# A change to a kernel

A Trainium2 kernel in Tile. Each change is traced through the code before it is run; then its result is given, and at the end why.

## The inputs

From the reference program:

~~~python
D_MODEL = 1024
BATCH = 1
SEQ = 512
DEPTH = 1
A_HEADS = 8
A_LAT = 128
A_HEAD_DIM = 64
IDX_HEADS = 8
IDX_DIM = 64
TOPK_MAX = 256
B_HEADS = 8
B_KV_HEADS = 2
B_HEAD_DIM = 64
WINDOW = 128
BLOCK = 128
N_BUCKETS = 32
MAX_DISTANCE = 128
N_BIAS_HEADS = A_HEADS + B_HEADS
N_GROUPS = 4
EXPERTS_PER_GROUP = 8
N_EXPERTS = N_GROUPS * EXPERTS_PER_GROUP
EXPERT_TOPK = 2
D_EXPERT = 256
ALPHA = (2 * DEPTH) ** 0.25
BETA = (8 * DEPTH) ** -0.25
LN_EPS = 1e-5
RMS_EPS = 1e-6
IN_WIDTHS = (A_HEADS * A_LAT, A_LAT, IDX_HEADS * IDX_DIM, IDX_DIM, IDX_HEADS,
             B_HEADS * B_HEAD_DIM, B_KV_HEADS * B_HEAD_DIM, B_KV_HEADS * B_HEAD_DIM, D_MODEL, D_MODEL)
IN_WIDTH = (A_HEADS * A_LAT + A_LAT + IDX_HEADS * IDX_DIM + IDX_DIM + IDX_HEADS
            + B_HEADS * B_HEAD_DIM + 2 * B_KV_HEADS * B_HEAD_DIM + 2 * D_MODEL)
kernel_name = "hybrid_dsa_swa_sink_hmoe_deepnorm"
_drawn_inputs = setup_inputs
def setup_inputs(seed: int = 0) -> dict:
    key = jax.random.key(seed)
    ks = jax.random.split(key, 20)
    f32 = jnp.float32
    def nrm(k, shape, scale):
        return jax.random.normal(k, shape, f32) * scale
    a_width = A_HEADS * A_HEAD_DIM
    b_width = B_HEADS * B_HEAD_DIM
    return {
        "x": nrm(ks[0], (BATCH, SEQ, D_MODEL), 1.0),
        "w_in": nrm(ks[1], (DEPTH, D_MODEL, IN_WIDTH), D_MODEL ** -0.5),
        "kv_norm_g": 1.0 + nrm(ks[2], (DEPTH, A_LAT), 0.02),
        "w_uv": nrm(ks[3], (DEPTH, A_HEADS, A_LAT, A_HEAD_DIM), A_LAT ** -0.5),
        "w_branch_a": nrm(ks[4], (DEPTH, a_width, D_MODEL), a_width ** -0.5),
        "sinks": nrm(ks[5], (DEPTH, B_HEADS), 0.5),
        "w_branch_b": nrm(ks[6], (DEPTH, b_width, D_MODEL), b_width ** -0.5),
        "w_out": nrm(ks[7], (DEPTH, D_MODEL, D_MODEL), BETA * D_MODEL ** -0.5),
        "rel_bias": nrm(ks[8], (N_BUCKETS, N_BIAS_HEADS), 0.5),
        "ln1_g": 1.0 + nrm(ks[9], (DEPTH, D_MODEL), 0.02),
        "ln1_b": nrm(ks[10], (DEPTH, D_MODEL), 0.02),
        "w_group": nrm(ks[11], (DEPTH, D_MODEL, N_GROUPS), D_MODEL ** -0.5),
        "b_group": nrm(ks[12], (DEPTH, N_GROUPS), 0.01),
        "w_router": nrm(ks[13], (DEPTH, D_MODEL, N_EXPERTS), D_MODEL ** -0.5),
        "b_router": nrm(ks[14], (DEPTH, N_EXPERTS), 0.01),
        "w_gate": nrm(ks[15], (DEPTH, N_EXPERTS, D_MODEL, D_EXPERT), D_MODEL ** -0.5),
        "w_up": nrm(ks[16], (DEPTH, N_EXPERTS, D_MODEL, D_EXPERT), D_MODEL ** -0.5),
        "w_down": nrm(ks[17], (DEPTH, N_EXPERTS, D_EXPERT, D_MODEL), BETA * D_EXPERT ** -0.5),
        "ln2_g": 1.0 + nrm(ks[18], (DEPTH, D_MODEL), 0.02),
        "ln2_b": nrm(ks[19], (DEPTH, D_MODEL), 0.02),
    }
def setup_inputs(seed=0):
    import zlib
    import numpy as np
    out = dict(_drawn_inputs(seed))
    spreads = {}
    factors = {'kv_norm_g': 8.0,
     'sinks': 161.165,
     'b_group': 18.506,
     'b_router': 23.113,
     'ln2_g': 24.559,
     'ln2_b': 24.033,
     'w_branch_b': 3.843}
    for name, (base, spread) in spreads.items():
        noise = np.random.default_rng([zlib.crc32(name.encode()), seed]).standard_normal(out[name].shape)
        drawn = base * np.exp(spread * noise) if base else spread * noise
        out[name] = __import__('jax').numpy.asarray(drawn.astype(out[name].dtype))
    for name, factor in factors.items():
        out[name] = (out[name] * factor).astype(out[name].dtype)
    return out
~~~

## The kernel

This version passes the check below. Parts that the changes do not touch are left out, as marked.

~~~python
import functools
import math
from contextlib import ExitStack
import concourse.bass as bass
import concourse.tile as tile
from concourse import mybir
from concourse.masks import make_identity
from concourse._compat import with_exitstack
F32 = mybir.dt.float32
F32R = mybir.dt.float32r
BF16 = mybir.dt.bfloat16
I32 = mybir.dt.int32
AF = mybir.ActivationFunctionType
ALU = mybir.AluOpType
AX = mybir.AxisListType
PSUM = bass.MemoryType.PSUM
DRAM = bass.MemoryType.DRAM
P = 128
D = 1024
T = 512
NB = 4
KC = 8
NE = 32
CAP = 64
NEG = -float(2.0 ** 100)
GONE = -3.0e38
ALPHA = 2.0 ** 0.25
LN_EPS = 1e-5
RMS_EPS = 1e-6
PAGES = 20
WARM = 14
OV_AT = 8
LOOP_AT = 15
PRE = [3, 6]
WO_PRE = {9: 8, 15: 16}
ORDER = ["k", "i0", "i1", "i2", "i3", "t0", "t1", "t2", "t3", "K", "b0", "g0", "b1", "g1", "b2", "g2", "b3", "g3",
         "q0", "q1", "q2", "q3", "g4", "q4", "g5", "q5", "g6", "q6", "g7", "q7"] + [f"g{i}" for i in range(8, 16)]
TILES = [n for n in ORDER if n[0] != "t"]
SWA_AT = "g3"
DSA_FILL = (1, 1)
@with_exitstack
def block_kernel(ctx: ExitStack, tc: tile.TileContext, xT, x, w_tm, w_in, w_uv, w_br, w_out, relb, oh,
                 kv_g, sinks, ln1_g, ln1_b, ln1_t, w_rt, b_rt, w_up, w_dn, ln2_g, ln2_b, out):
    nc = tc.nc
    const = ctx.enter_context(tc.tile_pool(name="const", bufs=1))
    dram = ctx.enter_context(tc.tile_pool(name="dram", bufs=1, space=DRAM))
    psum = ctx.enter_context(tc.tile_pool(name="psum", bufs=1, space=PSUM))
    small = ctx.enter_context(tc.tile_pool(name="small", bufs=4))
    pages = ctx.enter_context(tc.tile_pool(name="pages", bufs=1))
    def bank(tag, bufs):
        return psum.tile([P, 512], F32, name=tag, tag=tag, bufs=bufs)
    def mm_bank():
        return bank("mm", 2)
    def qk_bank():
        return bank("qk", 2)
    def tr_bank():
        return bank("tr", 2)
    def pv_bank():
        return bank("pv", 2)
    def page(dt, name):
        return pages.tile([P, 2048], dt, name=name, tag="pg", bufs=PAGES)
    def temp(dt, name, tag="ms"):
        return pages.tile([P, 512], dt, name=name, tag=tag, bufs={"ms": 4, "lg": 6, "pt": 6}[tag])
    def bcast(src, n):
        return bass.AP(tensor=src.tensor, offset=src.offset, ap=[[0, P], [1, n]])
    def split(raw, hi, lo):
        nc.scalar.activation(hi, raw, AF.Copy)
        nc.vector.tensor_sub(lo, raw, hi.bitcast(F32))
    def mm3(o, a, b, start, stop):
        nc.tensor.matmul(o, a[0], b[0], start=start, stop=False)
        nc.tensor.matmul(o, a[0], b[1], start=False, stop=False)
        nc.tensor.matmul(o, a[1], b[0], start=False, stop=stop)
    raws, tiles = {}, {}
    at = {"load": 0, "split": 0}
    def w_load_upto(n):
        while at["load"] < min(n, len(TILES) // 2):
            i = at["load"]
            raws[i] = page(F32, "wraw")
            if i == 0:
                nc.sync.dma_start(raws[i][:, 0:1024], w_in[i][:, 0:1024])
            else:
                nc.sync.dma_start(raws[i], w_in[i])
            at["load"] += 1
    def w_split_upto(n):
        while at["split"] < min(n, len(TILES)):
            i = at["split"]
            w_load_upto(i // 2 + 1)
            hl = page(F32R, "whl")
            split(raws[i // 2][:, (i % 2) * 1024:(i % 2 + 1) * 1024], hl[:, 0:1024], hl[:, 1024:2048])
            v = hl.rearrange("p (s k c) -> p s k c", s=2, k=KC)
            tiles[i] = (v[:, 0], v[:, 1])
            at["split"] += 1
# ... lines 93 to 118 left out
    def fill(n):
        for _ in range(n):
            done.add(next(steps, None))
    def need(name):
        while name not in done:
            fill(1)
    iot = const.tile([P, T], F32, name="iot")
    nc.gpsimd.iota(iot, pattern=[[1, T]], base=1, channel_multiplier=0, allow_small_or_imprecise_dtypes=True)
    part1 = const.tile([P, 1], F32, name="part1")
    nc.gpsimd.iota(part1, pattern=[[0, 1]], base=1, channel_multiplier=1, allow_small_or_imprecise_dtypes=True)
    before = const.tile([P, P], BF16, name="before")
    nc.vector.tensor_scalar(before, iot[:, 0:P], part1, None, op0=ALU.is_gt)
    ones = const.tile([P, P], BF16, name="ones")
    nc.vector.memset(ones, 1.0)
    rank4 = const.tile([P, 4], F32, name="rank4")
    nc.vector.tensor_scalar(rank4, iot[:, 0:4], -1.0, 5.0, op0=ALU.mult, op1=ALU.add)
    info = const.tile([P, NB, 16, 5], BF16, name="info")
# ... lines 136 to 138 left out
    ident = const.tile([P, P], F32, name="ident")
    make_identity(nc, ident)
    identr = const.tile([P, P], F32R, name="identr")
    nc.vector.tensor_copy(identr, ident)
    tri = const.tile([P, P], F32, name="tri")
    nc.gpsimd.memset(tri, 0.0)
    nc.gpsimd.affine_select(out=tri, in_=tri, pattern=[[-1, P]], compare_op=ALU.is_ge, fill=NEG, base=0,
                            channel_multiplier=1)
    warm = temp(BF16, "warm")
    nc.vector.memset(warm, 0.0)
    relx = small.tile([33, 16], F32, name="relx", bufs=1)
# ... lines 150 to 152 left out
    dra = dram.tile([8, 640], F32, name="dra")
    drb = dram.tile([8, 384], F32, name="drb")
    ska = dram.tile([8, P, 256], F32, name="ska")
    skb = dram.tile([8, P, 512], F32, name="skb")
# ... lines 157 to 178 left out
    kvg = const.tile([P, P], F32, name="kvg")
    nc.sync.dma_start(kvg, bcast(kv_g, P))
    snk = const.tile([P, 8], F32, name="snk")
    nc.sync.dma_start(snk, bcast(sinks, 8))
    tmraw = page(F32, "tmraw")
    nc.sync.dma_start(tmraw, w_tm)
    pgV = page(F32, "pgV")
    ckv = pgV[:, 0:512].rearrange("p (b c) -> p b c", b=NB)
    vb = pgV[:, 512:1024].rearrange("p (b c) -> p b c", b=NB)
    widx = const.tile([P, NB, 8], F32, name="widx")
    def stack_heads(src_ps, n, scale, h, dst):
        for s in range(2):
            t = dst[(2 * h + s) // 4][:, ((2 * h + s) % 4) * T:((2 * h + s) % 4) * T + n]
            src = src_ps[s * 64:(s + 1) * 64, :n]
            nc.scalar.activation(t[0:64], src, AF.Copy, scale=scale)
            nc.vector.scalar_tensor_tensor(t[64:128], src, scale, t[0:64].bitcast(F32), op0=ALU.mult,
                                           op1=ALU.subtract)
    def stack_keys(src, t, s):
        a, b = (slice(z * 64, (z + 1) * 64) for z in (s, 1 - s))
        nc.scalar.activation(t[a, 0], src, AF.Copy)
        nc.vector.tensor_sub(t[a, 1], src, t[a, 0].bitcast(F32))
        nc.sync.dma_start(t[b].bitcast(F32), t[a].bitcast(F32))
    pgA = page(F32R, "pgA")
    pgB = page(F32R, "pgB")
    kidx = pgA[:, 0:1024].rearrange("p (s t) -> p s t", s=2)
    ckvT = pgB[:, 0:1024].rearrange("p (s t) -> p s t", s=2)
    ckh = pgB[:, 1024:1536].rearrange("p (b c) -> p b c", b=NB)
    ckl = pgB[:, 1536:2048].rearrange("p (b c) -> p b c", b=NB)
    msk = {3: pgA[:, 1024:1536], 2: pgA[:, 1536:1920], 1: const.tile([P, 256], F32R, name="msk1")}
    wT = temp(F32, "wT")
    tmh = page(F32R, "tmh")
    tml = page(F32R, "tml")
    tmhv = tmh.rearrange("p (k c) -> p k c", k=KC)
    tmlv = tml.rearrange("p (k c) -> p k c", k=KC)
    qs = [page(F32R, "qs") for _ in range(2)]
    raw_kv = temp(F32, "rawkv", "lg")
    ms4 = small.tile([P, NB], F32, name="ms4", bufs=1)
    def post_k(_, ps):
        stack_keys(ps[0:64], kidx, 0)
        nc.scalar.activation(wT[64:72], ps[64:72], AF.Copy, scale=8.0 ** -0.5)
    def post_t(b, ps):
        nc.scalar.activation(raw_kv[:, b * P:(b + 1) * P], ps[:, 0:128], AF.Copy)
        nc.scalar.activation(vb[:, b], ps[:, 128:256], AF.Copy)
        sq = small.tile([P, P], F32, name="sq", bufs=1)
        nc.scalar.activation(sq, raw_kv[:, b * P:(b + 1) * P], AF.Square, accum_out=ms4[:, b:b + 1])
    post["k"] = post_k
    post["i"] = lambda i, ps: stack_heads(ps, 384, 1.0, i, qs)
    post["t"] = post_t
    need("k")
    for a, n, h in ((0, 512, 0), (512, 128, 0), (640, 384, 8)):
        pr = qk_bank()
        nc.tensor.matmul(pr[0:8, 0:n], relx[:, h:h + 8], ohp[0:33, a:a + n], start=True, stop=True)
        nc.vector.tensor_copy(rows[0:8, a:a + n], pr[0:8, 0:n])
    nc.gpsimd.dma_start(dra, rows[0:8, 0:640])
    nc.gpsimd.dma_start(drb, rows[0:8, 640:1024])
    need("i0")
    tp = tr_bank()
    for b in range(NB):
        nc.tensor.transpose(tp[:, b * 8:b * 8 + 8], wT[64:72, b * P:(b + 1) * P], ident[64:72, 64:72])
    nc.vector.tensor_copy(widx, tp[:, 0:32].rearrange("p (b h) -> p b h", b=NB))
    pgS = page(F32, "pgS")
    score = {1: pgS[:, 0:256], 2: pgS[:, 256:640], 3: pgS[:, 640:1152]}
    def index_score(b, h):
        n = (b + 1) * P
# ... lines 243 to 247 left out
        nc.tensor.matmul(ps[:, :n], lh, kidx[:, 1, :n], start=False, stop=True)
        rl = temp(F32, "rl")
        nc.scalar.activation(rl[:, :n], ps[:, :n], AF.Relu, scale=0.125)
        if h == 0:
# ... lines 252 to 265 left out
    def topk_steps():
        for b in range(1, NB):
            acc = score[b]
            for r in range(16):
                mx = small.tile([P, 8], F32, name="mx8")
                nc.vector.max(out=mx, in_=acc)
                yield 1
                nc.vector.match_replace(out=acc, in_to_replace=mx, in_values=acc, imm_value=GONE)
                yield 1
            nc.vector.tensor_scalar(msk[b], acc, -2.0e38, NEG, op0=ALU.is_gt, op1=ALU.mult)
            yield 1
    tk = topk_steps()
    def topk(n):
        for _ in range(n):
            next(tk, 0)
    def spread(n, row, cols, sk):
        per = 2048 // n
        t = [page(F32, "bias") for _ in range(8 // per)]
        nc.scalar.dma_start(sk, bass.AP(tensor=row.tensor, offset=row.offset + P - 1,
                                        ap=[[cols, 8], [-1, P], [1, n]]))
        for j, pg in enumerate(t):
            nc.scalar.dma_start(pg.rearrange("p (h n) -> p h n", h=per),
                                sk[j * per:(j + 1) * per].rearrange("h p n -> p h n"))
        return [t[h // per][:, (h % per) * n:(h % per + 1) * n] for h in range(8)]
    tgs = []
    def post_g(i, ps):
        if i % 4 == 0:
            tgs.append(page(F32, "tg"))
        c = (i % 4) * T
        nc.scalar.activation(tgs[i // 4][:, c:c + T], ps, AF.Tanh, scale=0.5)
    kbs = []
    def post_K(_, ps):
        pgK = page(F32R, "pgK")
        for g in range(2):
            t = pgK[:, g * 1024:(g + 1) * 1024].rearrange("p (s t) -> p s t", s=2)
            stack_keys(ps[g * 64:(g + 1) * 64], t, g)
            kbs.append(t)
    qb = []
    def post_b(i, ps):
        if i % 2 == 0:
            qb.append(page(F32R, "qb"))
        stack_heads(ps, T, 0.125, i, qb)
# ... lines 308 to 312 left out
    for b in range(NB):
        nc.vector.scalar_tensor_tensor(ckv[:, b], raw_kv[:, b * P:(b + 1) * P], ms4[:, b:b + 1], kvg, op0=ALU.mult,
                                       op1=ALU.mult)
        topk(2)
    fill(4)
    tp = tr_bank()
    for b in range(NB):
        nc.tensor.transpose(tp[:, b * P:(b + 1) * P], ckv[:, b], ident)
    nc.scalar.activation(ckvT[:, 0], tp, AF.Copy)
    nc.vector.tensor_sub(ckvT[:, 1], tp, ckvT[:, 0].bitcast(F32))
    tb_bias = spread(256, drb, 384, ska)
    while SWA_AT not in done:
        fill(1)
        topk(1)
    ybh = page(F32R, "ybh").rearrange("p (i t) -> p i t", i=4)
    ybl = page(F32R, "ybl").rearrange("p (i t) -> p i t", i=4)
    def swa_logits(b):
        n = P if b == 0 else 2 * P
        per = 512 // n
        m8 = small.tile([P, 8], F32, name="m8")
        Ls = []
        for c in range(8 // per):
            psq = qk_bank()
            L = temp(F32, "Lb", "lg")
            for ii in range(per):
                h = c * per + ii
                o = psq[:, ii * n:(ii + 1) * n]
                lh = qb[h // 4][:, (h % 4) * T + b * P:(h % 4) * T + (b + 1) * P]
                ks = slice((b + 1) * P - n, (b + 1) * P)
                nc.tensor.matmul(o, lh, kbs[h // 4][:, 0, ks], start=True, stop=False)
                nc.tensor.matmul(o, lh, kbs[h // 4][:, 1, ks], start=False, stop=True)
            for ii in range(per):
                h = c * per + ii
                Ls.append(L[:, ii * n:(ii + 1) * n])
                nc.vector.tensor_tensor_reduce(Ls[h], psq[:, ii * n:(ii + 1) * n], tb_bias[h][:, 256 - n:], 1.0,
                                               snk[:, h:h + 1], ALU.add, ALU.max, m8[:, h:h + 1])
            fill(1)
            topk(1)
        return Ls, m8
    def swa_probs(b, Ls, m8):
        s8 = small.tile([P, 8], F32, name="s8a")
        nm = small.tile([P, 8], F32, name="nm")
        nc.vector.tensor_scalar(nm, m8, -1.0, None, op0=ALU.mult)
        se = small.tile([P, 8], F32, name="se")
        nc.vector.tensor_add(se, nm, snk)
        for h in range(8):
            nc.scalar.activation(Ls[h], Ls[h], AF.Exp, bias=nm[:, h:h + 1], accum_out=s8[:, h:h + 1])
        nc.scalar.activation(se, se, AF.Exp)
        nc.vector.tensor_add(s8, s8, se)
        nc.vector.reciprocal(s8, s8)
        for h in range(8):
            nc.scalar.activation(Ls[h], Ls[h], AF.Copy, scale=s8[:, h:h + 1])
    def swa_out(b, Ls):
        n = P if b == 0 else 2 * P
        py = pv_bank()
        parts = [(s, g) for s in range(n // P) for g in range(2)]
        pts = {}
        def turn(s, g):
            tp = tr_bank()
            for i in range(4):
                nc.tensor.transpose(tp[:, i * P:(i + 1) * P], Ls[g * 4 + i][:, s * P:(s + 1) * P], ident)
            pt = temp(F32, "ptb", "pt")
            if g == 0:
                nc.scalar.activation(pt, tp, AF.Copy)
            else:
                nc.vector.tensor_copy(pt, tp)
            pts[s, g] = pt
        turn(*parts[0])
        for x in range(len(parts)):
            if x + 1 < len(parts):
                turn(*parts[x + 1])
            fill(1)
# ... lines 385 to 393 left out
    def post_q(h, o):
        if h % 2 == 0:
            ql[h // 2] = page(F32R, "ql").rearrange("p (h s t) -> p h s t", h=2, s=2)
        t = ql[h // 2][:, h % 2]
        nc.scalar.activation(t[:, 0], o, AF.Copy, scale=sc)
        nc.vector.scalar_tensor_tensor(t[:, 1], o, sc, t[:, 0].bitcast(F32), op0=ALU.mult, op1=ALU.subtract)
    post["q"] = post_q
    lg = {0: swa_logits(0)}
    swa_probs(0, *lg[0])
    for b in range(NB):
        if b + 1 < NB:
            lg[b + 1] = swa_logits(b + 1)
            swa_probs(b + 1, *lg[b + 1])
        fill(1)
        topk(2)
        swa_out(b, lg.pop(b)[0])
    topk(200)
    ta_bias = spread(512, dra, 640, skb)
    yah = page(F32R, "yah").rearrange("p (i t) -> p i t", i=4)
    yal = page(F32R, "yal").rearrange("p (i t) -> p i t", i=4)
    split(ckv, ckh, ckl)
    def dsa_logits(h):
        t = ql[h // 2][:, h % 2]
        La, Lb_, Lc = (temp(F32, "La", "lg") for _ in range(3))
        Ls = {0: La[:, 0:128], 1: La[:, 128:384], 2: Lb_[:, 0:384], 3: Lc}
        m4 = small.tile([P, 4], F32, name="ma4")
        for b in range(NB):
            n = (b + 1) * P
            c0 = P if b == 1 else 0
            if b != 1:
                psq = qk_bank()
            o = psq[:, c0:c0 + n]
            tq = slice(b * P, (b + 1) * P)
            nc.tensor.matmul(o, t[:, 0, tq], ckvT[:, 0, :n], start=True, stop=False)
            nc.tensor.matmul(o, t[:, 0, tq], ckvT[:, 1, :n], start=False, stop=False)
            if b:
                nc.tensor.matmul(o, identr, msk[b], start=False, stop=False)
            nc.tensor.matmul(o, t[:, 1, tq], ckvT[:, 0, :n], start=False, stop=True)
            nc.vector.tensor_tensor_reduce(Ls[b], o, ta_bias[h][:, T - n:], 1.0, -3.0e38, ALU.add, ALU.max,
                                           m4[:, b:b + 1])
            if b:
                fill(DSA_FILL[0])
        s4 = small.tile([P, 4], F32, name="sa4")
        nm = small.tile([P, 4], F32, name="nma")
        nc.vector.tensor_scalar(nm, m4, -1.0, None, op0=ALU.mult)
        for b in range(NB):
            nc.scalar.activation(Ls[b], Ls[b], AF.Exp, bias=nm[:, b:b + 1], accum_out=s4[:, b:b + 1])
        nc.vector.reciprocal(s4, s4)
        for b in range(NB):
            if b < 2:
                nc.vector.tensor_scalar(Ls[b], Ls[b], s4[:, b:b + 1], None, op0=ALU.mult)
            else:
                nc.scalar.activation(Ls[b], Ls[b], AF.Copy, scale=s4[:, b:b + 1])
        return Ls
    wuv = pgV[:, 1024:1536].rearrange("p (h d) -> p h d", h=8)
    nc.scalar.dma_start(wuv, w_uv.rearrange("p (h d) -> p h d", h=8))
    oTs = {}
    def dsa_out(h, Ls):
        po = pv_bank()
        grps = ((0,), (1,), (2, 3))
        pts = {}
        def turn(g):
            tp = tr_bank()
            w = 0
            for s in g:
                for b in range(s, NB):
                    nc.tensor.transpose(tp[:, w:w + P], Ls[b][:, s * P:(s + 1) * P], ident)
                    w += P
            ph, pl = temp(F32R, "ptah", "pt"), temp(F32R, "ptal", "pt")
            nc.scalar.activation(ph[:, :w], tp[:, :w], AF.Copy)
            nc.vector.tensor_sub(pl[:, :w], tp[:, :w], ph[:, :w].bitcast(F32))
            pts[g] = (ph, pl)
        turn(grps[0])
        for x in range(3):
# ... lines 468 to 472 left out
            for s in grps[x]:
                n = (NB - s) * P
                mm3(po[:, s * P:], (ckh[:, s], ckl[:, s]), (ph[:, c:c + n], pl[:, c:c + n]), s == 0, s == 3)
                c += n
        oT = temp(F32, "oT")
        nc.scalar.activation(oT, po, AF.Copy)
        oTs[h] = oT
    def dsa_up(i):
        pu = pv_bank()
        for s in range(2):
            nc.tensor.matmul(pu[s * 64:(s + 1) * 64], wuv[:, 2 * i + s], oTs[2 * i + s], start=True, stop=True)
        nc.scalar.activation(yah[:, i], pu, AF.Copy)
        nc.vector.tensor_sub(yal[:, i], pu, yah[:, i].bitcast(F32))
    need("q0")
    lg = {0: dsa_logits(0)}
    for h in range(8):
        if h + 1 < 8:
            need(f"q{h + 1}")
            lg[h + 1] = dsa_logits(h + 1)
        if h and h % 2 == 0:
            dsa_up(h // 2 - 1)
        dsa_out(h, lg.pop(h))
    fill(2)
    dsa_up(3)
# ... lines 497 to 500 left out
    def br_prep(j):
        if j < 8:
            if j % 2 == 0:
                braws[j // 2] = page(F32, "braw")
                nc.sync.dma_start(braws[j // 2], w_br[j // 2])
            bhl = page(F32R, "bhl")
            split(braws[j // 2][:, (j % 2) * 1024:(j % 2 + 1) * 1024], bhl[:, 0:1024], bhl[:, 1024:2048])
            bhls[j] = bhl.rearrange("p (z s k c) -> p z s k c", z=2, s=2, k=4)
    woraw = {}
    def wo_load(i):
        woraw[i] = page(F32, "woraw")
        nc.sync.dma_start(woraw[i], w_out[i])
    def wo_prep(i):
        hi, lo = page(F32R, "woh"), page(F32R, "wol")
        raw = woraw.pop(i)
        for z in range(2):
            c = slice(z * 1024, (z + 1) * 1024)
            split(raw[:, c], hi[:, c], lo[:, c])
        for k in range(KC):
            wo[i, k] = (hi[:, k * 256:(k + 1) * 256], lo[:, k * 256:(k + 1) * 256])
# ... lines 521 to 525 left out
    def load_pieces(n):
        for e, q in pieces[loaded["n"]:n]:
            t = page(F32, "wexp")
            if q < 2:
                nc.sync.dma_start(t, w_up[e, q])
                ups.setdefault(e, []).append(t)
            else:
                nc.sync.dma_start(t, w_dn[e])
                dns[e] = t
        loaded["n"] = max(n, loaded["n"])
    sel = const.tile([P, NB, NE], BF16, name="sel")
    wts = const.tile([P, NB, NE], F32, name="wts")
    key = const.tile([P, NB, NE], F32, name="key")
    lgt = const.tile([P, NB, 36], F32, name="lgt")
    lgm = const.tile([P, NB, NE], F32, name="lgm")
    tops = const.tile([P, 2, NB], F32, name="tops")
    wrt = const.tile([P, KC, 36], F32, name="wrt")
    nc.sync.dma_start(wrt, w_rt.rearrange("p (k c) -> p k c", k=KC))
    ln1c = const.tile([P, 2, KC], F32, name="ln1c")
    nc.sync.dma_start(ln1c, ln1_t.rearrange("p (z k) -> p z k", z=2))
    cst = const.tile([P, 2, 36], F32, name="cst")
    def route_consts():
        brt = temp(F32, "brt")[:, 0:36]
        nc.sync.dma_start(brt, bcast(b_rt, 36))
        bw = temp(F32, "bw")[:, 0:KC * 36].rearrange("p (k c) -> p k c", k=KC)
        nc.vector.tensor_tensor(bw, wrt, ln1c[:, 1, :, None].to_broadcast([P, KC, 36]), ALU.mult)
        nc.vector.tensor_tensor(wrt, wrt, ln1c[:, 0, :, None].to_broadcast([P, KC, 36]), ALU.mult)
        one = temp(F32, "one")[:, 0:P]
        nc.vector.memset(one, 1.0)
        pc = qk_bank()
        for z, w_ in enumerate((wrt, bw)):
            for k in range(KC):
                nc.tensor.matmul(pc[:, z * 36:(z + 1) * 36], one, w_[:, k], start=(k == 0), stop=(k == KC - 1))
        nc.vector.tensor_copy(cst[:, 0], pc[:, 0:36])
        nc.vector.tensor_add(cst[:, 1], pc[:, 36:72], brt)
# ... lines 561 to 601 left out
    def stats(z, st, q):
        nc.vector.bn_stats(st[:, q], z[:, q * T:(q + 1) * T])
    def deviation(st, eps):
        mv = small.tile([P, 2], F32, name="mv")
        nc.vector.bn_aggr(mv, st)
        rs = small.tile([P, 1], F32, name="rs")
        nc.vector.tensor_scalar(rs, mv[:, 1:2], eps, None, op0=ALU.add)
        nc.scalar.activation(rs, rs, AF.Sqrt)
        nc.vector.reciprocal(rs, rs)
        return mv, rs
    def normalise(z, mv, rs):
        sh = small.tile([P, 1], F32, name="sh")
        nc.vector.scalar_tensor_tensor(sh, mv[:, 0:1], -1.0, rs, op0=ALU.mult, op1=ALU.mult)
        nc.scalar.activation(z, z, AF.Identity, scale=rs, bias=sh)
    def scale_shift(z, mv, rs, g, shared=False):
        for q in range(2):
            c = slice(q * T, (q + 1) * T)
            e = nc.gpsimd if shared and q else nc.vector
            if shared:
                e.tensor_mul(z[:, c], z[:, c], g[:, c])
                e.tensor_add(z[:, c], z[:, c], g[:, D + q * T:D + (q + 1) * T])
            else:
                e.scalar_tensor_tensor(z[:, c], z[:, c], mv[:, 0:1], g[:, c], op0=ALU.subtract, op1=ALU.mult)
                e.scalar_tensor_tensor(z[:, c], z[:, c], rs, g[:, D + q * T:D + (q + 1) * T], op0=ALU.mult,
                                       op1=ALU.add)
    plg = qk_bank()[:, 0:NB * 36].rearrange("p (b c) -> p b c", b=NB)
    xts = {}
    def router_turn(b, q):
        tp = tr_bank()
        for k in range(2):
            c = (q * 2 + k) * P
            nc.tensor.transpose(tp[:, k * P:(k + 1) * P], acc[b][:, c:c + P], ident)
        xt = temp(F32, "x1T")
        nc.scalar.activation(xt[:, 0:256], tp[:, 0:256], AF.Copy)
        xts[b, q] = xt
    def router_part(b, q):
        xt = xts.pop((b, q))
        for k in range(2):
            nc.tensor.matmul(plg[:, b], xt[:, k * P:(k + 1) * P], wrt[:, q * 2 + k],
                             start=(b == 0 and q == 0 and k == 0), stop=(q == 3 and k == 1), skip_group_check=True)
    def route(b, mv, rs):
        r = small.tile([P, 4], F32, name="rr", bufs=2)
        nc.vector.tensor_scalar(r[:, 0:1], mv[:, 0:1], -1.0, None, op0=ALU.mult)
        lg = lgt[:, b]
        nc.vector.scalar_tensor_tensor(lg, cst[:, 0], r[:, 0:1], plg[:, b], op0=ALU.mult, op1=ALU.add)
        nc.vector.scalar_tensor_tensor(lg, lg, rs, cst[:, 1], op0=ALU.mult, op1=ALU.add)
        gm = tops[:, 0, b:b + 1]
        nc.vector.tensor_reduce(gm, lg[:, 0:4], axis=AX.X, op=ALU.max)
        gv = small.tile([P, 4], F32, name="gv", bufs=2)
        nc.vector.scalar_tensor_tensor(gv, lg[:, 0:4], gm, rank4, op0=ALU.is_equal, op1=ALU.mult)
        nc.vector.tensor_reduce(r[:, 1:2], gv, axis=AX.X, op=ALU.max)
        nc.vector.tensor_scalar(gv, gv, r[:, 1:2], NEG, op0=ALU.is_lt, op1=ALU.mult)
        nc.vector.tensor_tensor(lgm[:, b].rearrange("p (g e) -> p g e", g=4),
                                lg[:, 4:36].rearrange("p (g e) -> p g e", g=4),
                                gv[:, :, None].to_broadcast([P, 4, 8]), ALU.add)
        mx = small.tile([P, 16], F32, name="mx16", bufs=2)
# ... lines 658 to 660 left out
        s32 = small.tile([P, NE], F32, name="s32", bufs=2)
# ... lines 662 to 664 left out
    def queue(b):
        pp = qk_bank()
        for bb in range(b):
            nc.tensor.matmul(pp[:, 0:NE], ones, sel[:, bb], start=(bb == 0), stop=False)
        nc.tensor.matmul(pp[:, 0:NE], before, sel[:, b], start=(b == 0), stop=True)
        nc.vector.scalar_tensor_tensor(key[:, b], pp[:, 0:NE], 1.0, sel[:, b], op0=ALU.add, op1=ALU.mult)
    def route_weights():
        eg = small.tile([P, NB, 4], F32, name="eg", bufs=1)
        nc.vector.tensor_tensor(eg, lgt[:, :, 0:4], tops[:, 0, :, None].to_broadcast([P, NB, 4]), ALU.subtract)
        nc.scalar.activation(eg, eg, AF.Exp)
        nc.vector.tensor_tensor(wts, lgm, tops[:, 1, :, None].to_broadcast([P, NB, NE]), ALU.subtract)
        nc.scalar.activation(wts, wts, AF.Exp)
        r = small.tile([P, 2, NB], F32, name="wr", bufs=1)
# ... lines 678 to 681 left out
        nc.vector.reciprocal(r[:, 0], r[:, 0])
        nc.vector.tensor_tensor(wts, wts, r[:, 0, :, None].to_broadcast([P, NB, NE]), ALU.mult)
        wp = small.tile([P, NB, 16], F32, name="wp", bufs=1)
        nc.vector.tensor_add(wp, wts[:, :, 0:16], wts[:, :, 16:32])
# ... lines 686 to 689 left out
    tok = const.tile([P, 16], F32, name="tok")
    wsl = const.tile([P, 16], F32, name="wsl")
    idx = const.tile([P, 16], I32, name="idx")
    def slots(i0, i1):
        pi = qk_bank()
        for i in range(i0, i1):
            G = temp(BF16, "G")[:, 0:T].rearrange("p (b s) -> p b s", b=NB)
            kv = key.rearrange("p b (s e) -> p b s e", s=2)[:, :, :, i:i + 1]
            nc.vector.tensor_tensor(G.rearrange("p b (s c) -> p b s c", s=2),
                                    iot[:, None, None, 0:CAP].to_broadcast([P, NB, 2, CAP]),
                                    kv.to_broadcast([P, NB, 2, CAP]), ALU.is_equal)
            for b in range(NB):
                nc.tensor.matmul(pi[:, i * 8:i * 8 + 5], G[:, b], info[:, b, i], start=(b == 0), stop=(b == NB - 1))
        v = small.tile([P, 16, 8], F32, name="sl", bufs=1)
# ... lines 704 to 710 left out
    x1d = dram.tile([T, D], F32, name="x1d")
    first = {0: [pv_bank(), pv_bank()]}
    def places_of(i, b):
        G = temp(F32, "G1")[:, 0:P]
        kv = key[:, b].rearrange("p (s e) -> p s e", s=2)[:, :, i:i + 1]
        nc.vector.tensor_tensor(G.rearrange("p (s c) -> p s c", s=2), iot[:, None, 0:CAP].to_broadcast([P, 2, CAP]),
                                kv.to_broadcast([P, 2, CAP]), ALU.is_equal)
        return G
    def first_gather(i, b):
        G = places_of(i, b)
        for k in range(KC):
            nc.tensor.matmul(first[i][k // 4][:, (k % 4) * P:(k % 4 + 1) * P], acc[b][:, k * P:(k + 1) * P], G,
                             start=(b == 0 and k % 4 == 0), stop=(b == NB - 1 and k % 4 == 3), skip_group_check=True)
    sts = [small.tile([P, 2, 6], F32, name="st") for _ in range(NB)]
    def normed(b):
        mv, rs = deviation(sts[b], LN_EPS)
        route(b, mv, rs)
        normalise(acc[b], mv, rs)
        scale_shift(acc[b], mv, rs, g1, True)
        nc.gpsimd.dma_start(x1d[b * P:(b + 1) * P], acc[b])
    units = [(q, b) for q in range(2) for b in range(NB)] + [(q, b) for b in range(NB) for q in (2, 3)]
    due = {}
    def later(n, f, *args):
        due.setdefault(n, []).append((f, args))
    for n in range(len(units) + 6):
        if n < len(units):
            q, b = units[n]
            if n in (4, 6):
# ... lines 739 to 757 left out
        for f, args in due.pop(n, ()):
            f(*args)
        if n == len(units) + 2:
            first[1] = [mm_bank(), mm_bank()]
            for b in range(3):
                first_gather(1, b)
    first_gather(1, 3)
    def gather(ix, m=P):
        pg = page(F32, "xg")
        nc.gpsimd.memset(pg[:, 0:D], 0.0)
        nc.gpsimd.indirect_dma_start(out=pg[0:m, 0:D], out_offset=None, in_=x1d[:, :],
                                     in_offset=bass.IndirectOffsetOnAxis(ap=ix, axis=0),
                                     bounds_check=T - 1, oob_is_err=False)
        return pg
    def evac_x(banks, o):
        r = []
        for q in range(2):
            c = o[:, q * T:(q + 1) * T]
            nc.scalar.activation(c, banks[q], AF.Copy)
            r += [c[:, k * P:(k + 1) * P] for k in range(4)]
        return r
    def transposed(pg):
        banks = []
        for q in range(2):
            tp = tr_bank()
            for k in range(4):
                c = (q * 4 + k) * P
                nc.tensor.transpose(tp[:, k * P:(k + 1) * P], pg[:, c:c + P], ident)
            banks.append(tp)
        return evac_x(banks, pg[:, D:2 * D])
    def run(parts, n):
        for _ in range(n):
            if parts:
                parts.pop(0)()
    def up_proj(xt, up, ph=None, parts=()):
        n = len(up)
        m = n * CAP
        ph = ph or mm_bank()
        for k in range(KC):
            for s in range(n):
                nc.tensor.matmul(ph[s * 64:(s + 1) * 64], xt[k][:, s * 64:(s + 1) * 64],
                                 up[s][k // 4][:, (k % 4) * T:(k % 4 + 1) * T], start=(k == 0), stop=(k == KC - 1))
            if k >= 2:
                run(parts, 1)
        h = temp(F32, "h")
        nc.scalar.activation(h[:m, 0:256], ph[:m, 0:256], AF.Silu)
        nc.vector.tensor_mul(h[:m, 0:256], h[:m, 0:256], ph[:m, 256:512])
        return h
    def turn_hidden(h, n, parts=()):
        m = n * CAP
        tp = tr_bank()
        for f in range(2):
            nc.tensor.transpose(tp[:, f * m:(f + 1) * m], h[:m, f * P:(f + 1) * P], ident[:m, :m])
        hT = temp(F32, "hT")
        nc.scalar.activation(hT[:, 0:2 * m], tp[:, 0:2 * m], AF.Copy)
        run(parts, KC)
        return hT
    def down_half(hT, dn, hf):
        m = len(dn) * CAP
        py = pv_bank()
        for f in range(2):
            for s in range(len(dn)):
                c = f * m + s * 64
                nc.tensor.matmul(py[s * 64:(s + 1) * 64], hT[:, c:c + 64],
                                 dn[s][:, f * D + hf * T:f * D + (hf + 1) * T], start=(f == 0), stop=(f == 1))
        return py[:m]
    def down_proj(h, dn, w_, parts=()):
        m = len(dn) * CAP
        hT = turn_hidden(h, len(dn), parts)
        r = []
        for hf in range(2):
            py = down_half(hT, dn, hf)
            yh_, yl_ = temp(F32R, "yh", ("lg", "pt")[hf]), temp(F32R, "yl", ("lg", "pt")[hf])
            nc.scalar.activation(yh_[:m], py, AF.Copy, scale=w_)
            nc.vector.scalar_tensor_tensor(yl_[:m], py, w_, yh_[:m].bitcast(F32), op0=ALU.mult, op1=ALU.subtract)
            r.append((yh_[:m], yl_[:m]))
        return r
    def places(tk_, m):
        ct = temp(F32R, "ct", "pt")
        nc.vector.tensor_scalar(ct[:m], iot[:m], tk_, None, op0=ALU.is_equal)
        return ct[:m]
    def combine(ct, y):
        def part(hf, b):
            pc = qk_bank()
            for z in range(2):
                nc.tensor.matmul(pc, ct[:, b * P:(b + 1) * P], y[hf][z], start=(z == 0), stop=(z == 1))
            a = acc[b][:, hf * T:(hf + 1) * T]
            nc.vector.tensor_add(a, a, pc)
        return [functools.partial(part, hf, b) for hf in range(2) for b in range(NB)]
    cnt = const.tile([P, NE], F32, name="cnt")
    ovt = const.tile([P, NE], F32, name="ovt")
    ovi = const.tile([P, NE], F32, name="ovi")
    ovk = const.tile([P, 4, NB], F32, name="ovk")
    novi = const.tile([P, 1], I32, name="novi")
    jc = const.tile([P, 1], F32, name="jc")
    tv = const.tile([P, NB, 2], F32, name="tv")
    for b in range(NB):
        nc.vector.tensor_scalar(tv[:, b, 0:1], part1, float(b * P), None, op0=ALU.add)
    nc.vector.memset(tv[:, :, 1:2], 1.0)
    nc.vector.memset(jc, 1.0)
    def overflow_tiles():
        pn = mm_bank()
        for b in range(NB):
            nc.tensor.matmul(pn[:, 0:NE], ones, sel[:, b], start=(b == 0), stop=(b == NB - 1))
        nc.vector.tensor_copy(cnt, pn[:, 0:NE])
        nc.vector.tensor_scalar(ovt, cnt, float(CAP), None, op0=ALU.is_gt)
        for m in range(2, T // CAP):
            nc.vector.scalar_tensor_tensor(ovt, cnt, float(m * CAP), ovt, op0=ALU.is_gt, op1=ALU.add)
        with nc.allow_low_precision("small whole numbers"):
            nc.vector.tensor_reduce(novi, ovt, axis=AX.X, op=ALU.add)
        o = small.tile([P, NE], F32, name="ov", bufs=1)
        nc.vector.memset(o, 1.0)
        nc.vector.tensor_tensor_scan(ovi, o, ovt, 0.0, op0=ALU.mult, op1=ALU.add)
        nc.vector.tensor_sub(o, ovi, ovt)
        nc.vector.tensor_scalar(o, o, float(CAP), -float(CAP), op0=ALU.mult, op1=ALU.add)
        g = small.tile([P, NB, NE], F32, name="ovg", bufs=1)
        nc.vector.tensor_tensor(g, key, o[:, None, :].to_broadcast([P, NB, NE]), ALU.add)
        nc.vector.scalar_tensor_tensor(g, key, float(CAP), g, op0=ALU.is_gt, op1=ALU.mult)
        nc.vector.tensor_reduce(ovk[:, 0], g, axis=AX.X, op=ALU.max)
        nc.vector.tensor_reduce(ovk[:, 1], g, axis=AX.X, op=ALU.add)
        nc.vector.tensor_sub(ovk[:, 1], ovk[:, 1], ovk[:, 0])
        w2 = small.tile([P, NB, NE], F32, name="ovw", bufs=1)
        for z in range(2):
            nc.vector.tensor_tensor(w2, g, ovk[:, z, :, None].to_broadcast([P, NB, NE]), ALU.is_equal)
            nc.vector.tensor_mul(w2, w2, wts)
            nc.vector.tensor_reduce(ovk[:, 2 + z], w2, axis=AX.X, op=ALU.add)
    def overflow_tile(j):
        o = small.tile([P, NE], F32, name="ov", bufs=1)
        nc.vector.tensor_scalar(o, ovi, j, None, op0=ALU.is_le)
        ef = small.tile([P, 1], F32, name="ef", bufs=1)
        nc.vector.tensor_reduce(ef, o, axis=AX.X, op=ALU.add)
        ei = small.tile([P, 1], I32, name="ei", bufs=1)
        nc.vector.tensor_scalar(ei, ef, float(NE - 1), None, op0=ALU.min)
        er = nc.values_load(ei[0:1, 0:1], engines=[mybir.EngineType.SP], min_val=0, max_val=NE - 1)
        jt = small.tile([P, 1], F32, name="jt", bufs=1)
        if isinstance(j, float):
            nc.vector.memset(jt, j * CAP)
        else:
            nc.vector.tensor_scalar(jt, j, float(CAP), None, op0=ALU.mult)
        kk = small.tile([P, 2, NB], F32, name="ovkk", bufs=1)
        nc.vector.tensor_scalar(kk, ovk[:, 0:2], jt, None, op0=ALU.subtract)
        og, ow = (temp(F32, "og").rearrange("p (z b c) -> p z b c", z=2, b=NB) for _ in range(2))
        nc.vector.tensor_tensor(og, iot[:, None, None, 0:CAP].to_broadcast([P, 2, NB, CAP]),
                                kk[:, :, :, None].to_broadcast([P, 2, NB, CAP]), ALU.is_equal)
        nc.vector.tensor_tensor(ow, og, ovk[:, 2:4, :, None].to_broadcast([P, 2, NB, CAP]), ALU.mult)
        so = small.tile([P, 3], F32, name="ovs", bufs=1)
        for c, m_ in enumerate((og, ow)):
            po = mm_bank()
            for b in range(NB):
                for z in range(2):
                    nc.tensor.matmul(po[0:CAP, 0:2], m_[:, z, b], tv[:, b], start=(b == 0 and z == 0),
                                     stop=(b == NB - 1 and z == 1))
            nc.vector.tensor_copy(so[0:CAP, c:c + 1], po[0:CAP, c:c + 1])
        nc.vector.tensor_scalar(so[0:CAP, 2:3], so[0:CAP, 0:1], 0.0, 4096.0, op0=ALU.is_equal, op1=ALU.mult)
        io = small.tile([P, 1], I32, name="ovi_", bufs=1)
        nc.vector.scalar_tensor_tensor(io[0:CAP], so[0:CAP, 0:1], -1.0, so[0:CAP, 2:3], op0=ALU.add, op1=ALU.add)
        pg = gather(io[0:CAP, 0:1], CAP)
        up = [page(F32, "wup") for _ in range(2)]
        dn = page(F32, "wdn")
        for q in range(2):
            nc.sync.dma_start(up[q], w_up[bass.ds(er, 1), q].rearrange("o p n -> (o p) n"))
        nc.sync.dma_start(dn, w_dn[bass.ds(er, 1)].rearrange("o p n -> (o p) n"))
        return pg, [up], [dn], so[0:CAP, 0:1], so[0:CAP, 1:2]
    xg0 = page(F32, "xg0")
    xt = {i: evac_x(first[i], xg0[:, i * D:(i + 1) * D]) for i in range(2)}
# ... lines 923 to 927 left out
    def stage(w):
        if w == "ov":
            jobs[w] = overflow_tile(0.0)
        else:
            pg = None
            load_pieces(6 * w + 6)
            if w >= 2:
                pg = gather(idx[:, w:w + 1])
            es = (w, w + 16)
            jobs[w] = (pg, [ups[e] for e in es], [dns[e] for e in es], tok[:, w:w + 1], wsl[:, w:w + 1])
    for w in work[:2]:
        stage(w)
    slots(2, 4)
    stage(work[2])
    late = []
    for n, w in enumerate(work):
        if n % 2 == 0 and 4 + n < 16:
            slots(4 + n, 6 + n)
        if n == 2:
            overflow_tiles()
        if n + 3 < len(work):
            stage(work[n + 3])
        if n + 3 == len(work):
            g2 = page(F32, "ln2")
            nc.sync.dma_start(g2[:, 0:D], bcast(ln2_g, D))
            nc.sync.dma_start(g2[:, D:2 * D], bcast(ln2_b, D))
        if w == LOOP_AT:
            nov = nc.values_load(novi[0:1, 0:1], min_val=0, max_val=15)
            with tc.For_i(1, nov, 1):
                pg, up, dn, tk_, w_ = overflow_tile(jc)
                y = down_proj(up_proj(transposed(pg), up), dn, w_)
                run(combine(places(tk_, CAP), y), 8)
                nc.vector.tensor_scalar(jc, jc, 1.0, None, op0=ALU.add)
        pg, up, dn, tk_, w_ = jobs.pop(w)
        h = up_proj(xt.pop(w), up, None if n else pv_bank(), late)
        if n + 1 < len(work):
            ct = places(tk_, len(up) * CAP)
            if work[n + 1] not in xt:
                xt[work[n + 1]] = transposed(jobs[work[n + 1]][0])
            late = combine(ct, down_proj(h, dn, w_, late))
    run(late, 8)
    zs = page(F32, "zs")
    pz = [qk_bank() for _ in range(2)]
    for b in range(NB):
        G = places_of(15, b)
        for hf in range(2):
            nc.tensor.matmul(pz[hf], G, acc[b][:, hf * T:(hf + 1) * T], start=(b == 0), stop=(b == NB - 1))
    for hf in range(2):
        nc.scalar.activation(zs[:, hf * T:(hf + 1) * T], pz[hf], AF.Copy)
    ins = small.tile([P, 2, NB, 2], F32, name="ins", bufs=1)
    k15 = key.rearrange("p b (s e) -> p b s e", s=2)[:, :, :, 15]
    nc.vector.tensor_scalar(ins[:, 0], k15, float(CAP), None, op0=ALU.is_le)
    nc.vector.scalar_tensor_tensor(ins[:, 0], k15, 0.0, ins[:, 0], op0=ALU.is_gt, op1=ALU.mult)
    nc.vector.tensor_reduce(ins[:, 1, :, 0], ins[:, 0], axis=AX.X, op=ALU.add)
    nc.vector.tensor_scalar(ins[:, 1, :, 1], tv[:, :, 0], -1.0, None, op0=ALU.add)
    idl = small.tile([P, NB], I32, name="idl", bufs=1)
    nc.vector.scalar_tensor_tensor(idl, ins[:, 1, :, 0], 4096.0, ins[:, 1, :, 1], op0=ALU.mult, op1=ALU.add)
    def store(rows, ix):
        nc.gpsimd.indirect_dma_start(out=out[:, :], out_offset=bass.IndirectOffsetOnAxis(ap=ix, axis=0), in_=rows,
                                     in_offset=None, bounds_check=T - 1, oob_is_err=False)
    def finish(z, ix, shared):
        st = small.tile([P, 2, 6], F32, name="st")
        for q in range(2):
            stats(z, st, q)
        mv, rs = deviation(st, LN_EPS / ALPHA ** 2)
        if shared:
            normalise(z, mv, rs)
        scale_shift(z, mv, rs, g2, shared)
        store(z, ix)
    hT = turn_hidden(h, 2)
    for hf in range(2):
        z = zs[:, hf * T:(hf + 1) * T]
        nc.vector.scalar_tensor_tensor(z, down_half(hT, dn, hf), w_, z, op0=ALU.mult, op1=ALU.add)
    for b in range(NB):
        finish(acc[b], idl[:, b:b + 1], True)
    finish(zs[:, 0:D], idx[:, 15:16], False)
def _buckets(dist):
    import numpy as np
    n = np.maximum(dist, 0)
    nf = np.maximum(n, 1).astype(np.float32)
    large = 16 + (np.log(nf / np.float32(16)) / np.float32(math.log(8.0)) * np.float32(16)).astype(np.int32)
    return np.where(n < 16, n, np.minimum(large, 31))
def _layout(i):
    import numpy as np
# ... lines 1012 to 1017 left out
    def cols(a, n):
        return w[:, a:a + n]
    r["w_tm"] = c(np.concatenate([cols(1024, P), cols(2376, P)], 1).reshape(KC, P, 256)
                  .transpose(1, 0, 2)).reshape(P, KC * 256)
    at = {"i": 1152, "b": 1736, "q": 0, "K": 2248}
    def tile_cols(n):
        if n == "k":
            return np.concatenate([cols(1664, 64)] + [cols(1728, 8)] * 8, 1)
        j = int(n[1:] or 0)
        return cols(2504 + j % 2 * D + j // 2 * P, P) if n[0] == "g" else cols(at[n[0]] + j * P, P)
    tl = [tile_cols(n) for n in TILES]
    tl = np.stack(tl).reshape(17, 2, KC, P, P)
# ... lines 1030 to 1052 left out
    r["b_rt"] = c(np.concatenate([i["b_group"][0], i["b_router"][0]]))
    up = np.stack([i["w_gate"][0], i["w_up"][0]], 2).reshape(NE, 2, 4, P, 512)
    r["w_up"] = c(up.transpose(0, 1, 3, 2, 4)).reshape(NE, 2, P, 2048)
    r["w_dn"] = c(i["w_down"][0].reshape(NE, 2, P, D).transpose(0, 2, 1, 3)).reshape(NE, P, 2048)
    return r
_INS = ["xT", "x", "w_tm", "w_in", "w_uv", "w_br", "w_out", "relb", "oh", "kv_g", "sinks", "ln1_g", "ln1_b", "ln1_t",
        "w_rt", "b_rt", "w_up", "w_dn", "ln2_g", "ln2_b"]
def kernel(**inputs):
# ... lines 1061 to 1067 left out
    for name in _INS:
        a = laid[name]
        arrays[f"in_{name}_dram"] = a
        args.append(nc.dram_tensor(f"in_{name}_dram", a.shape, mybir.dt.from_np(a.dtype), kind="ExternalInput").ap())
    args.append(nc.dram_tensor("out_0_dram", (T, D), F32, kind="ExternalOutput").ap())
    with _tile.TileContext(nc) as tc:
        block_kernel(tc, *args)
    r = _run(nc, [arrays], core_ids=[0])
    return r.results[0]["out_0_dram"].reshape(1, T, D)
~~~

## The check

Each version is built for the chip and then run in the instruction-level simulator with its race detector on. The run must end, and the outputs must be finite and agree with the reference within bounds. A version can fail by a data race, a semaphore race, a deadlock, NaN or inf, wrong values, a read of memory that it has not written, or a refusal by the build. The simulator fills memory that was never written with NaN and refuses most reads of bytes that still belong to an earlier tile. Tile gives a tile its slot at its first write; tiles of one tag take their slots in the order in which the code first writes them, while other ready work may be reordered; a deadlock over slots is found when the kernel is built. The race detector takes semaphore waits and drains, with what follows from them, as order. Queue order serves between TensorE's matmuls and transposes, except in the row-tile case below; on another engine it does not order a compute instruction's write after an earlier compute instruction's read, whatever the distance. It also counts as data races, when nothing orders them, two engines on one PSUM bank and 32-partition quadrant, reads included; two matmuls from different row tiles of one tiling mode into one bank and quadrant; and two Pool instructions in which different Q7 cores both read or both write the same 16 partitions, the cores being counted from each operand's start partition. A wait on an engine's compute instruction covers its earlier compute instructions. Most reads of SBUF or PSUM bytes last written under another tensor's name are refused, padding included.

## Change 1, to the kernel above

~~~diff
--- before.py
+++ after.py
@@ -60,7 +60,7 @@
     def page(dt, name):
         return pages.tile([P, 2048], dt, name=name, tag="pg", bufs=PAGES)
     def temp(dt, name, tag="ms"):
-        return pages.tile([P, 512], dt, name=name, tag=tag, bufs={"ms": 4, "lg": 6, "pt": 6}[tag])
+        return pages.tile([P, 512], dt, name=name, tag=tag, bufs=4)
     def bcast(src, n):
         return bass.AP(tensor=src.tensor, offset=src.offset, ap=[[0, P], [1, n]])
     def split(raw, hi, lo):
@@ -211,7 +211,7 @@
     tmhv = tmh.rearrange("p (k c) -> p k c", k=KC)
     tmlv = tml.rearrange("p (k c) -> p k c", k=KC)
     qs = [page(F32R, "qs") for _ in range(2)]
-    raw_kv = temp(F32, "rawkv", "lg")
+    raw_kv = pgV[:, 1536:2048]
     ms4 = small.tile([P, NB], F32, name="ms4", bufs=1)
     def post_k(_, ps):
         stack_keys(ps[0:64], kidx, 0)
@@ -331,9 +331,10 @@
         per = 512 // n
         m8 = small.tile([P, 8], F32, name="m8")
         Ls = []
+        pgL = page(F32, "Lb")
         for c in range(8 // per):
             psq = qk_bank()
-            L = temp(F32, "Lb", "lg")
+            L = pgL[:, c * 512:(c + 1) * 512]
             for ii in range(per):
                 h = c * per + ii
                 o = psq[:, ii * n:(ii + 1) * n]
@@ -414,8 +415,8 @@
     split(ckv, ckh, ckl)
     def dsa_logits(h):
         t = ql[h // 2][:, h % 2]
-        La, Lb_, Lc = (temp(F32, "La", "lg") for _ in range(3))
-        Ls = {0: La[:, 0:128], 1: La[:, 128:384], 2: Lb_[:, 0:384], 3: Lc}
+        pgL = page(F32, "La")
+        Ls = {0: pgL[:, 0:128], 1: pgL[:, 128:384], 2: pgL[:, 512:896], 3: pgL[:, 1024:1536]}
         m4 = small.tile([P, 4], F32, name="ma4")
         for b in range(NB):
             n = (b + 1) * P
@@ -827,13 +828,13 @@
         r = []
         for hf in range(2):
             py = down_half(hT, dn, hf)
-            yh_, yl_ = temp(F32R, "yh", ("lg", "pt")[hf]), temp(F32R, "yl", ("lg", "pt")[hf])
+            yh_, yl_ = temp(F32R, "yh", "pt"), temp(F32R, "yl", "pt")
             nc.scalar.activation(yh_[:m], py, AF.Copy, scale=w_)
             nc.vector.scalar_tensor_tensor(yl_[:m], py, w_, yh_[:m].bitcast(F32), op0=ALU.mult, op1=ALU.subtract)
             r.append((yh_[:m], yl_[:m]))
         return r
     def places(tk_, m):
-        ct = temp(F32R, "ct", "pt")
+        ct = temp(F32R, "ct")
         nc.vector.tensor_scalar(ct[:m], iot[:m], tk_, None, op0=ALU.is_equal)
         return ct[:m]
     def combine(ct, y):
~~~

### Trace

1. The hunks.
- H1: `temp` gives every tag `bufs=4`. "ms" stays at 4 and "pt" drops from 6 to 4. Tag "lg" loses its printed users.
- H2: `raw_kv` becomes `pgV[:, 1536:2048]`, a slice of a "pg" page.
- H3: each `swa_logits` takes one "pg" page `pgL`, cut into 512-column parts by `c`.
- H4: each `dsa_logits` takes one "pg" page, with columns 0:384, 512:896 and 1024:1536.
- H5: in `down_proj` all four of `yh_`, `yl_` (two halves) use tag "pt". Before, half 0 was in "lg".
- H6: `places` moves `ct` from "pt" to "ms".
No semaphore or PSUM tag is touched.

2. Space. "pt" shrinks by 2 tiles of 2 KiB, and "lg" by up to 6 tiles. The "pg" count stays at `PAGES`. The total falls, so there is nothing to sum.

3. H2: do the columns of `pgV` clash? `ckv` is 0:512, `vb` is 512:1024 and `wuv` is 1024:1536, so 1536:2048 is unused in print. `post_t` writes `raw_kv[:, b*P:(b+1)*P]` for b = 0..3, which covers all 512 columns before the `ckv` step reads them. Dtype and partition start are unchanged, and `Square` and the Vector op read SBUF legally. The bytes are written under the name that reads them. This one closes on the four `post_t` writes.

4. H3: coverage and indices. For b = 0, n = 128 and per = 4, so c = 0, 1 uses columns 0:1024. For b = 1..3, n = 256 and per = 2, so c = 0..3 uses columns 0:2048. `Ls.append(L[:, ii * n:(ii + 1) * n])` gives 128 or 256 columns per head inside its part. `tensor_tensor_reduce` writes each slice before the Exp and the transposes read it. The columns 1024:2048 left unwritten at b = 0 are never read, since `swa_out` reads `Ls[g * 4 + i][:, s * P:(s + 1) * P]` with s = 0 only. The values hold.

5. H4: coverage. `Ls[0]` has 128 columns, `Ls[1]` 256, `Ls[2]` 384 and `Ls[3]` 512 (1024:1536). All are disjoint, and each is written by its reduce with n = 128, 256, 384, 512. The values hold here too.

6. H3 and H4: do the new pages fit in 20? In the sliding-window phase the long holders in print are pgV, pgA, pgB, pgS, pgK, two qb, one bias page (per = 8), ybh, ybl, up to four tg, up to four ql, and two `pgL` at once, because `lg[b + 1]` is made before `swa_out(b)`. That is 14 without tg or ql growth beyond one tg and one ql, and 20 with all of them. The streamed `wraw` and `whl` pages come on top. How quickly `stream` advances per `fill` is in the left-out lines 93 to 118, so how many tg and ql pages are live is not fixed by print. In the DSA phase the holders in print are pgV, pgA, pgB, up to four tg, up to four ql, two bias, ybh, ybl, yah, yal and two `pgL`, at most 19, with ql freed pair by pair. This is tight and possibly short, but it cannot be decided from print.

7. H1 on `swa_out`: does "pt" suffice there? `turn(*parts[0])`, then `turn(*parts[x + 1])` before part x is used, keeps 2 `ptb` live. Four slots are enough.

8. H1 on `dsa_out`: `turn` takes `ph` and `pl`, and the visible pattern starts with `turn(grps[0])` and then loops x = 0..2. If the hidden lines 468 to 472 turn x + 1 ahead, as in `swa_out`, 2 + 2 = 4 tiles are live, which just fits. The third group's pair can take the first group's slots after the `mm3` of group 0. Nothing here demands a fifth.

9. H6: does "ms" still suffice in the work loop? In a pass n the first writes are in order: G, G (from `slots`), `h`, `ct`, `hT`. `ct` of pass n−1 is read by the `late` parts: six in `up_proj` (k = 2..7) and the last two at `run(parts, KC)` in `turn_hidden`, after `hT` is written. At that `hT` write the live tiles are the old ct, the new ct and hT, so 3 of 4. At G, G the old ct plus two gives 3. At `overflow_tile` the old ct, og and ow give 3. Inside the `For_i` body og and ow are finished before h, then come hT and ct, with the old ct held from outside, so at most 4. No "ms" first write waits on a reader that depends on it.

10. H5 in the ordinary pass: the old `yh`, `yl` are four tiles in "pt". `down_proj` calls `turn_hidden(h, len(dn), parts)`, which runs all remaining `late` parts before `down_half` and the first new `yh_`. The old parts need only qk banks, `ct`, the old y and `acc`, nothing from the new y. So the four slots free up, and the new four take them. Trips n = 0, 1 and a middle trip all run this way, and the demand is 4.

11. H5 at the overflow loop: who holds "pt" when `w == LOOP_AT` (15)? The definition of `work` is left out, but its first entries have gathered tiles 0 and 1 (`xt` for i in range(2)), and the code after the loop treats 15 as the final tile (`places_of(15, b)`, `idx[:, 15:16]`, with the last h and dn). So 15 has a predecessor, and at that predecessor `n + 1 < len(work)` is true: `late = combine(ct, down_proj(h, dn, w_, late))`. `late` then holds 8 unissued closures over `y[0][0], y[0][1], y[1][0], y[1][1]`, four "pt" tiles already written. `stage`, the ln2 loads and the loop come next in code. None of them calls `run(late, ...)`.

12. Inside `with tc.For_i(1, nov, 1)`: `y = down_proj(up_proj(transposed(pg), up), dn, w_)` is given no `late` (parts is `()`), so it issues none of the held parts. It first writes `yh_` for hf = 0, which needs a "pt" slot. Slots 0..3 belong to the predecessor's y. Their last readers are the matmuls of `part(hf, b)`, traced only at `h = up_proj(xt.pop(w), up, ..., late)`, after the loop closes.

13. Could the scheduler lift those readers ahead of the loop? They come in the code after the whole loop body and its back edge, and each first writes a qk bank, which must follow the body's qk banks in the order of first writes, so they stay behind the loop, while the body's writes wait for them. The trip count being possibly 0 at run time does not help, because slots are assigned when the body is scheduled at build. In the old version half 0 sat in "lg" (2 held + 2 in the body of 6), and "pt" had 2 held y + 1 held ct + 2 + 1 = 6 of 6. That exact fit is what the change breaks: the new demand on "pt" is 4 held + 4 in the body against 4 slots.

14. Weighing. Values, coverage and operand legality of the moved tiles hold. The page budget in step 6 is a possible earlier stall of the same kind. The certain fault is in steps 11 to 13: the loop body's first `yh_` waits for a release that only code after the loop can give. It does not depend on schedule or data, and it would be met as the kernel is built, before any simulation. The forecast is a slot deadlock found by the build.

Verdict before the run: it deadlocks (chance of passing: 4 in 100).

### Result

The version deadlocked.

~~~text
DeadlockException: Deadlock detected!
Tile og_5757 (needed by I-5725, BassTileLoopBlock from kernel.py::957) is waiting for a slot of tag 'ms' of pool 'pages' (bufs=4); only 1 of that tag's slots is held (by ct_5666), but this control-flow block can't start until as many are free as its body uses.
If the tiles on a line above must be live at the same time, raise bufs= for their tag or give some of them another tag.
  line 1074, in kernel: with _tile.TileContext(nc) as tc:
~~~

## Trying a fix

The message names "ms": the loop block, waiting to place `og_5757`, needs as many free slots as its body uses, while `ct_5666` holds 1 of 4. The body writes `og`, `ow`, `h`, `hT` and, since `places` moved `ct` to "ms", `ct`: five tiles over four slots. The held `ct` is the predecessor's. Its readers sit in `late`, which is run only by `up_proj` after the loop. Step 9 let the body start beside it. The `places` line set this off; without it the body's four would have four free slots. `late` likewise keeps four "pt" tiles of `y`, while the body writes four: steps 11 to 13, not named by the message. A repair must leave both tags enough free slots before the block. Running `late` there does so and keeps every line of the change.

~~~diff
--- before.py
+++ after.py
@@ -954,4 +954,5 @@
             nc.sync.dma_start(g2[:, D:2 * D], bcast(ln2_b, D))
         if w == LOOP_AT:
+            run(late, 8)
             nov = nc.values_load(novi[0:1, 0:1], min_val=0, max_val=15)
             with tc.For_i(1, nov, 1):
~~~

All eight parts now precede the loop, so the old `ct` and four `y` tiles can be released, leaving four free slots in each tag. The body's `ct` follows the last reads of `og` and can reuse a slot, as the body's eight "qk" banks already share two. `run` pops the list, so no part runs twice; only the order of additions into `acc` changes. No space is added. A page shortage or another fault hidden after the loop remains the main risk. Chance of passing: 86 in 100.

The patched version passed the check.

The run confirms that issuing the held parts before the block lets the kernel build and pass; it was not run on a chip. Whether "pt" alone would have deadlocked stays untested. The patch cures the fault for the check, keeps every changed line and gives up interleaving `late` with the `LOOP_AT` trip's `up_proj`. "run only by `up_proj`" is false: that call takes six parts, the final `run(late, 8)` two. That a predecessor of 15 left them rests on left-out `work`; the held `ct_5666` bears it out, since in the printed code only an earlier trip calls `places` before the block.

## Why change 1 failed

The rule, which comes from the message, is that a control-flow block starts only when as many slots of a tag are free as its body uses. A tile whose last readers are traced after the block and cannot be scheduled ahead of it therefore takes a slot away from it. Before the change `ct` was in "pt", so nothing in "ms" was held over the loop. The two tags in which `late` held tiles had room: "lg" 2 plus 2 in 6, and "pt" by step 13's count.

On a chip. The build stops while the instructions are being ordered, so no program exists and nothing reaches a chip.

The trace in hindsight. The outcome was forecast through the wrong tag: steps 11 to 14 blame "pt" and `yh_`, while the message is about "ms". The mechanism, `late` held over the loop, is the same.

Step 9 is false in "so at most 4": the block claims its body's four slots together, and the held `ct` makes 5 against 4. Its last sentence is false too: the block that first writes `og` waits for the readers of the held `ct`, and they come after the block.

Step 12 is false in "traced only at": six of the eight parts are traced in that `up_proj`, the last two at the final `run(late, 8)`.

Step 14 is false in "the loop body's first `yh_` waits": the reported wait is `og`'s, for the block's start. The "pt" count, 4 held plus 4 in the body against 4, is likely a second deadlock that no run showed alone.

Steps 6 and 8 were left open on left-out lines. The patched version keeps the pages and the four "pt" slots of the change and passes, so both suffice there.

To carry over. When a tile changes tag, a tag loses slots or a reader moves past a control-flow block, check for each such block, here a `For_i`, that the slots held by tiles whose last readers come after it, plus all the slots its body uses of that tag, fit in `bufs`; do not count only what is live at one moment inside the body.
